# A change to a kernel

A Trainium2 kernel in Tile. Each change is traced through the code before it is run; then its result is given, and at the end why.

## The inputs

From the reference program:

~~~python
D_MODEL = 1024
BATCH = 1
SEQ = 256
DEPTH = 2
MEM_LEN = 256
RMS_EPS = 1e-6
ROPE_THETA = 500000.0
ROPE_FRACTION = 4
Q_BLOCK = 128
MOBA_HEADS = 6
MOBA_DIM = 64
MOBA_BLOCK = 256
MOBA_TOPK = 3
MOBA_Q_BLOCK = 64
DIFF_HEADS = 4
DIFF_QK_DIM = 32
DIFF_V_DIM = 64
SB_HEADS = 6
SB_DIM = 64
XATTN_HEADS = 4
XATTN_DIM = 128
MOBA_W = MOBA_HEADS * MOBA_DIM
DIFF_QK_W = DIFF_HEADS * 2 * DIFF_QK_DIM
DIFF_W = DIFF_HEADS * DIFF_V_DIM
SB_W = SB_HEADS * SB_DIM
D_MIX = MOBA_W + DIFF_W + SB_W
IN_SPLIT_SIZES = (MOBA_W, MOBA_W, MOBA_W, MOBA_W,
                  DIFF_QK_W, DIFF_QK_W, DIFF_W, DIFF_W,
                  SB_W, SB_W, SB_W, SB_W)
D_IN = 4 * MOBA_W + 2 * DIFF_QK_W + 2 * DIFF_W + 4 * SB_W
XATTN_W = XATTN_HEADS * XATTN_DIM
kernel_name = "hybrid_moba_diff_stickbreak_memxattn"
_drawn_inputs = setup_inputs
def setup_inputs(seed: int = 0) -> dict:
    key = jax.random.key(seed)
    ks = jax.random.split(key, 20)
    f32 = jnp.float32
    def w(k, shape, fan_in):
        return jax.random.normal(k, shape, f32) * (fan_in ** -0.5)
    def gain(k, shape):
        return 1.0 + 0.02 * jax.random.normal(k, shape, f32)
    offsets = jax.random.randint(ks[2], (BATCH, 1), 0, 4096, dtype=jnp.int32)
    positions = offsets + jnp.arange(SEQ, dtype=jnp.int32)[None, :]
    return {
        "x": jax.random.normal(ks[0], (BATCH, SEQ, D_MODEL), f32),
        "mem": jax.random.normal(ks[1], (BATCH, MEM_LEN, D_MODEL), f32),
        "positions": positions,
        "attn_norm_g": gain(ks[3], (DEPTH, D_MODEL)),
        "w_in": w(ks[4], (DEPTH, D_MODEL, D_IN), D_MODEL),
        "w_out": w(ks[5], (DEPTH, D_MIX, D_MODEL), D_MIX),
        "diff_lambda_q1": 0.1 * jax.random.normal(ks[6], (DEPTH, DIFF_QK_DIM), f32),
        "diff_lambda_k1": 0.1 * jax.random.normal(ks[7], (DEPTH, DIFF_QK_DIM), f32),
        "diff_lambda_q2": 0.1 * jax.random.normal(ks[8], (DEPTH, DIFF_QK_DIM), f32),
        "diff_lambda_k2": 0.1 * jax.random.normal(ks[9], (DEPTH, DIFF_QK_DIM), f32),
        "diff_head_norm_g": gain(ks[10], (DEPTH, DIFF_V_DIM)),
        "xattn_norm_g": gain(ks[11], (DEPTH, D_MODEL)),
        "mem_norm_g": gain(ks[12], (DEPTH, D_MODEL)),
        "w_xq": w(ks[13], (DEPTH, D_MODEL, XATTN_W), D_MODEL),
        "w_xkv": w(ks[14], (DEPTH, D_MODEL, 2 * XATTN_W), D_MODEL),
        "w_xo": w(ks[15], (DEPTH, XATTN_W, D_MODEL), XATTN_W),
        "final_norm_g": gain(ks[16], (D_MODEL,)),
    }
def setup_inputs(seed=0):
    import zlib
    import numpy as np
    out = dict(_drawn_inputs(seed))
    spreads = {}
    factors = {'attn_norm_g': 3.625,
     'diff_lambda_q1': 8.0,
     'diff_lambda_k1': 3.314,
     'diff_lambda_k2': 4.37,
     'diff_head_norm_g': 7.868,
     'xattn_norm_g': 8.0,
     'mem_norm_g': 8.0,
     'final_norm_g': 2.857}
    for name, (base, spread) in spreads.items():
        noise = np.random.default_rng([zlib.crc32(name.encode()), seed]).standard_normal(out[name].shape)
        drawn = base * np.exp(spread * noise) if base else spread * noise
        out[name] = __import__('jax').numpy.asarray(drawn.astype(out[name].dtype))
    for name, factor in factors.items():
        out[name] = (out[name] * factor).astype(out[name].dtype)
    return out
~~~

## The kernel

This version passes the check below.

~~~python
import math
from contextlib import ExitStack, nullcontext
import numpy as np
import concourse.bass as bass
import concourse.tile as tile
from concourse import mybir
from concourse._compat import with_exitstack
from concourse.masks import make_identity
F32 = mybir.dt.float32
R = mybir.dt.float32r
I32 = mybir.dt.int32
AF = mybir.ActivationFunctionType
OP = mybir.AluOpType
AX = mybir.AxisListType
PS = bass.MemoryType.PSUM
DEPTH = 2
KT = 8
NEG = -1.0e30
EPS = 1e-6
INV = [1.0, 0.193922758102417, 0.03760603070259094, 0.00729266507551074,
       0.001414213445968926, 0.00027424818836152554, 5.3182957344688475e-05, 1.0313385246263351e-05,
       1.0, 0.03760603070259094, 0.001414213445968926, 5.3182957344688475e-05]
_C = dict(mq=0, mk=384, mv=768, mg=1152, dq=1536, dk=1792, dv=2048, dg=2304,
          sq=2560, sk=2944, sv=3328, sg=3712)
def _r(name, a, b):
    return list(range(_C[name] + a, _C[name] + b))
IN_GROUPS = {
    "W0": _r("sq", 0, 384) + _r("sk", 0, 128),
    "M": _r("sk", 128, 384) + _r("sv", 128, 384),
    "T3": _r("mv", 0, 384) + _r("sv", 0, 128),
    "T0": _r("dq", 0, 256) + _r("dk", 0, 256),
    "T1": _r("mq", 0, 384) + _r("mk", 0, 128),
    "T2": _r("mk", 128, 384) + _r("dv", 0, 256),
    "W2": _r("sg", 0, 384) + _r("dg", 0, 128),
    "W3": _r("dg", 128, 256) + _r("mg", 0, 384),
}
OUT_ORDER = [5, 6, 7, 3, 4, 0, 1, 2]
GATE_CHUNK = {"W2": [5, 6, 7, 3], "W3": [4, 0, 1, 2]}
LAYER = [(g, i) for g in ("W2", "W3", "W0", "M", "T0", "T3", "T2", "T1", "K") for i in range(4)]
LAYER += [("O0", 0), ("O0", 1), ("O1", 0), ("O1", 1), ("O0", 2), ("O1", 2), ("O0", 3), ("O1", 3)]
LAYER += [(g, i) for g in ("XQ", "V") for i in range(4)] + [(g, i) for i in range(2) for g in ("XO0", "XO1")]
ORDER = [(l, g, i) for l in range(DEPTH) for g, i in LAYER]
N_GRAN = {"O0": 4, "O1": 4, "XQ": 4, "K": 4, "V": 4, "XO0": 2, "XO1": 2}
N_GRAN.update({g: 4 for g in IN_GROUPS})
JOB_SHARE = 900.0
SB_WAIT, SB_PACE = 8000, 9000
DIFF_WAIT, DIFF_PACE, COMBINE_WAIT = 5000, 5000, 2500
MOBA_WAIT, MOBA_PACE, MOBA_NEXT = 4000, 6000, 700
XO_AHEAD = 4
X_WAIT, PT_WAIT, ROPE_WAIT = 4500, 1500, 5500
NORM_WAIT, FIRST_NORM, DN_AFTER = 12500, 17000, 6000
GAINS = dict(attn=0, xattn=16, mem=32)
LOOKAHEAD = 5
WARM = 18
PT_LAST = 2200
MIX_NORM = 14000
RSTD_WAIT = 2900, 2900
class Trunk:
    def __init__(self, ctx, tc, xT, memT, pos, gains, gfin, lam, hng, w, out):
        self.tc, self.nc = tc, tc.nc
        self.xT, self.memT, self.pos, self.gains_d, self.gfin_d, self.lam_d, self.hng_d, self.w, self.out = (
            xT, memT, pos, gains, gfin, lam, hng, w, out)
        P = lambda name, bufs=1, **k: ctx.enter_context(tc.tile_pool(name=name, bufs=bufs, **k))
        self.const = P("const")
        self.res = P("res")
        self.act = P("act")
        self.wp = P("wp")
        self.work = P("work", 2)
        self.ps = P("ps", 8, space=PS)
        self.now, self.jobs = 0.0, []
        self.stream = ORDER
        self.loaded = {}
        self.n_loaded = 0
    def bank(self):
        return self.ps.tile([128, 512], F32, name="bank")
    def job(self, gen, after=0.0):
        j = [self.now + after, gen]
        self.jobs.append(j)
        return j
    def _step(self, j):
        try:
            pe, wait = next(j[1])
            self.now += pe
            j[0] = self.now + wait
        except StopIteration:
            self.jobs.remove(j)
    def tick(self, ns):
        self.now += ns
        done = 0.0
        for j in list(self.jobs):
            if j[0] <= self.now and done < JOB_SHARE:
                t = self.now
                self._step(j)
                done += self.now - t
    def finish(self, *js):
        for j in js:
            while j in self.jobs:
                first = min((x for x in js if x in self.jobs), key=lambda x: x[0])
                self._step(first)
    def urgent(self):
        return self.tc.high_priority(offset=400)
    def tables(self, name):
        self.tc.keep_in_program_order(self.nc.scalar.preload_act_table_set(name))
    def load_next(self, parts=1, after=None):
        nc = self.nc
        key = self.stream[self.n_loaded]
        raw = self.wp.tile([128, 1024], F32, name="wraw", bufs=5)
        hi = self.wp.tile([128, 1024], R, name="whi", bufs=6)
        lo = self.wp.tile([128, 1024], R, name="wlo", bufs=6)
        n = 1024 // parts
        for i in range(parts):
            c = slice(i * n, i * n + n)
            nc.sync.dma_start(raw[:, c], self.w[self.n_loaded][:, c])
            if after:
                after.pop(0)()
            with self.urgent() if parts > 1 else nullcontext():
                nc.scalar.activation(hi[:, c], raw[:, c], AF.Copy)
                nc.vector.tensor_tensor(lo[:, c], raw[:, c], hi[:, c].bitcast(F32), OP.subtract)
        self.loaded[key] = (hi, lo)
        self.n_loaded += 1
    def gran(self, l, g, i):
        at = self.stream.index((l, g, i))
        while self.n_loaded < min(at + 1 + LOOKAHEAD, len(self.stream)):
            self.load_next()
        hi, lo = self.loaded[l, g, i]
        return hi.rearrange("p (k n) -> p k n", k=2), lo.rearrange("p (k n) -> p k n", k=2)
    def split(self, src, hi, lo):
        self.nc.scalar.activation(hi, src, AF.Copy)
        self.nc.vector.tensor_tensor(lo, src, hi.bitcast(F32), OP.subtract)
    def constants(self):
        nc, C = self.nc, self.const
        self.ident = C.tile([128, 128], F32, name="ident")
        make_identity(nc, self.ident)
        self.identR = C.tile([128, 128], R, name="identR")
        nc.gpsimd.tensor_copy(self.identR, self.ident)
        self.ones = C.tile([128, 1], F32, name="ones")
        nc.vector.memset(self.ones, 1.0)
        tmp = C.tile([128, 256], F32, name="ctmp")
        self.cmask = C.tile([128, 384], F32, name="cmask")
        nc.gpsimd.memset(self.cmask, 0.0)
        for c in (0, 256):
            nc.gpsimd.affine_select(self.cmask[:, c:c + 128], self.cmask[:, c:c + 128], [[-1, 128]],
                                    OP.is_ge, NEG, base=0, channel_multiplier=1)
        nc.gpsimd.memset(tmp, 0.0)
        for c in (0, 128):
            nc.gpsimd.affine_select(tmp[:, c:c + 128], tmp[:, c:c + 128], [[1, 128]],
                                    OP.is_gt, NEG, base=0, channel_multiplier=-1)
        self.smask = C.tile([128, 256], R, name="smask")
        nc.gpsimd.tensor_copy(self.smask, tmp)
        tri = C.tile([128, 128], F32, name="trif")
        nc.gpsimd.memset(tri, -1.0)
        self.allm = C.tile([128, 128], R, name="allm")
        nc.gpsimd.tensor_copy(self.allm, tri)
        nc.gpsimd.affine_select(tri, tri, [[-1, 128]], OP.is_ge, 0.0, base=0, channel_multiplier=1)
        self.trim = C.tile([128, 128], R, name="trim")
        nc.gpsimd.tensor_copy(self.trim, tri)
        self.halves = C.tile([128, 2], F32, name="halves")
        nc.gpsimd.memset(self.halves, 0.0)
        nc.gpsimd.memset(self.halves[0:64, 0:1], 1.0)
        nc.gpsimd.memset(self.halves[64:128, 1:2], 1.0)
        self.hng = C.tile([128, 2], F32, name="hng")
        nc.sync.dma_start(self.hng, self.hng_d)
        posi = C.tile([128, 2], I32, name="posi")
        nc.sync.dma_start(posi, self.pos)
        self.rope_tables(posi)
    def lambdas(self):
        nc, C = self.nc, self.const
        lam = C.tile([128, 8, 32], F32, name="lamv")
        nc.sync.dma_start(lam, bass.AP(tensor=self.lam_d.tensor, offset=self.lam_d.offset,
                                         ap=[[0, 128], [1, 256]]))
        dots = C.tile([128, 4], F32, name="dots")
        scr = C.tile([128, 32], F32, name="lscr")
        for i in range(4):
            nc.vector.tensor_tensor_reduce(scr, lam[:, 2 * i], lam[:, 2 * i + 1], 1.0, 0.0, OP.mult, OP.add,
                                           accum_out=dots[:, i:i + 1])
        nc.scalar.activation(dots, dots, AF.Exp)
        self.lam = C.tile([128, 2], F32, name="lam")
        self.hg = C.tile([128, 2], F32, name="hg")
        for l in range(DEPTH):
            li = 0.8 - 0.6 * math.exp(-0.3 * l)
            nc.vector.tensor_tensor(self.lam[:, l:l + 1], dots[:, 2 * l:2 * l + 1], dots[:, 2 * l + 1:2 * l + 2],
                                    OP.subtract)
            nc.vector.tensor_scalar(self.lam[:, l:l + 1], self.lam[:, l:l + 1], li, None, OP.add)
            nc.vector.tensor_scalar(self.hg[:, l:l + 1], self.hng[:, l:l + 1], 1.0 - li, None, OP.mult)
    def rope_tables(self, posi):
        nc, C = self.nc, self.const
        V = nc.gpsimd
        sh = [128, 2, 12]
        t = lambda n, dt=F32: C.tile(sh, dt, name=n)
        inv, a, k, p = t("inv"), t("ang"), t("ak"), t("ap")
        for j, v in enumerate(INV):
            nc.gpsimd.memset(inv[:, :, j:j + 1], v)
        posf = C.tile([128, 2], F32, name="posf")
        V.tensor_copy(posf, posi)
        V.tensor_tensor(a, inv, posf[:, :, None].to_broadcast(sh), OP.mult)
        magic = 1.5 * 2.0 ** 23
        inv2pi = 1.0 / (2.0 * math.pi)
        parts, rest = [], 2.0 * math.pi
        for s in (9, 21, 33):
            c = math.floor(rest * 2.0 ** s) / 2.0 ** s
            parts.append(c)
            rest -= c
        parts.append(float(np.float32(rest)))
        kh, kl = t("akh", R), t("akl")
        V.tensor_scalar(k, a, inv2pi, None, OP.mult)
        V.tensor_copy(kh, k)
        V.tensor_tensor(kl, k, kh.bitcast(F32), OP.subtract)
        kf = t("akf")
        for q in (kh, kl):
            V.tensor_scalar(kf, q.bitcast(F32), magic, None, OP.add)
            V.tensor_scalar(kf, kf, magic, None, OP.subtract)
            if q is kh:
                V.tensor_copy(kh, kf)
            else:
                V.tensor_copy(kl, kf)
        khf = kh.bitcast(F32)
        for c in parts:
            for q in (khf, kl):
                V.tensor_scalar(p, q, c, None, OP.mult)
                V.tensor_tensor(a, a, p, OP.subtract)
        V.tensor_scalar(k, a, inv2pi, None, OP.mult)
        V.tensor_scalar(k, k, magic, None, OP.add)
        V.tensor_scalar(k, k, magic, None, OP.subtract)
        for c in parts:
            V.tensor_scalar(p, k, c, None, OP.mult)
            V.tensor_tensor(a, a, p, OP.subtract)
        hf, z, sn, cs = t("hf"), t("hz"), t("sn"), t("cs")
        V.tensor_scalar(hf, a, 0.5, None, OP.mult)
        V.tensor_tensor(z, hf, hf, OP.mult)
        for o, first in ((sn, 15), (cs, 16)):
            n = first
            f = lambda n: (-1.0) ** (n // 2) / math.factorial(n)
            V.tensor_scalar(o, z, f(n), None, OP.mult)
            while n > 3:
                n -= 2
                V.tensor_scalar(o, o, f(n), None, OP.add)
                V.tensor_tensor(o, o, z, OP.mult)
        V.tensor_scalar(sn, sn, 1.0, None, OP.add)
        V.tensor_tensor(sn, sn, hf, OP.mult)
        V.tensor_scalar(cs, cs, 1.0, None, OP.add)
        V.tensor_tensor(cs, cs, sn, OP.mult)
        V.tensor_tensor(sn, sn, sn, OP.mult)
        self.sin, self.cos = t("sinr"), t("cosr")
        V.tensor_scalar(self.sin, cs, 2.0, None, OP.mult)
        V.tensor_scalar(self.cos, sn, -2.0, 1.0, OP.mult, OP.add)
    def x_split(self, src, gcol, tagn, add=None, later=False):
        nc = self.nc
        hi, lo = [], []
        sq = self.work.tile([128, 256], F32, name="sqacc", bufs=1)
        with self.urgent():
            for k in range(KT):
                if add:
                    nc.vector.tensor_tensor(src[k], add[k], src[k], OP.add)
                g = self.gains[:, gcol + k:gcol + k + 1]
                h = self.act.tile([128, 256], R, name=f"{tagn}h{k}")
                lw = self.act.tile([128, 256], R, name=f"{tagn}l{k}")
                nc.scalar.activation(h, src[k], AF.Copy, scale=g)
                nc.vector.scalar_tensor_tensor(lw, src[k], g, h.bitcast(F32), OP.mult, OP.subtract)
                hi.append(h)
                lo.append(lw)
        def squares():
            for k in range(KT):
                if k == 0:
                    nc.scalar.activation(sq, src[k], AF.Square)
                else:
                    s = self.work.tile([128, 256], F32, name="sq")
                    nc.scalar.activation(s, src[k], AF.Square)
                    nc.vector.tensor_tensor(sq, sq, s, OP.add)
        if later:
            return hi, lo, sq, squares
        squares()
        return hi, lo, sq
    def inv_root(self, src, mul, add, n, name):
        nc = self.nc
        W = lambda k: self.work.tile([128, n], F32, name=k + name)
        ms, y, t = W("ms"), W("rs"), W("rt")
        if mul == 1.0:
            nc.vector.tensor_scalar(ms, src, add, None, OP.add)
        else:
            nc.vector.tensor_scalar(ms, src, mul, add, OP.mult, OP.add)
        nc.scalar.activation(y, ms, AF.Ln)
        nc.scalar.activation(y, y, AF.Exp, scale=-0.5)
        if n == 1:
            nc.vector.scalar_tensor_tensor(t, y, ms, y, OP.mult, OP.mult)
        else:
            nc.vector.tensor_tensor(t, y, y, OP.mult)
            nc.vector.tensor_tensor(t, t, ms, OP.mult)
        nc.vector.tensor_scalar(t, t, -0.5, 1.5, OP.mult, OP.add)
        nc.vector.tensor_tensor(y, y, t, OP.mult)
        return y
    def rstd(self, sq, r, name="x", wait=1600):
        nc = self.nc
        ps = self.bank()
        for t in range(2):
            nc.tensor.matmul(ps[:, t:t + 1], sq[:, t * 128:(t + 1) * 128], self.ones, start=True, stop=True)
        with self.urgent():
            y = r["col"] = self.inv_root(ps[:, 0:2], 1.0 / 1024, EPS, 2, name)
        yield 350, wait
        pb = self.bank()
        for t in range(2):
            nc.tensor.transpose(pb[:, t * 128:(t + 1) * 128], y[:, t:t + 1].to_broadcast([128, 128]), self.ident)
        bc = r["bc"] = self.work.tile([128, 256], F32, name="rbc" + name, bufs=1)
        with self.urgent():
            nc.vector.tensor_copy(bc, pb[:, 0:256])
        yield 220, 0
    def chunks4(self):
        banks = [self.bank() for _ in range(2)]
        return [banks[m // 2][:, (m % 2) * 256:(m % 2) * 256 + 256] for m in range(4)]
    def w_stationary(self, l, g, xs, staged=None, outs=None, ks=None, ended=None, sep=False):
        nc = self.nc
        xh, xl = xs
        n = 2 * N_GRAN[g]
        outs = outs or self.chunks4()
        ks = ks or range(n)
        if staged is None:
            staged = n
        order = [(k, m) for k in ks if k < staged for m in range(4)]
        order += [(k, m) for m in range(4) for k in ks if k >= staged]
        w = {}
        for i, (k, m) in enumerate(order):
            if k // 2 not in w:
                w[k // 2] = self.gran(l, g, k // 2)
            whi, wlo = w[k // 2]
            kk, c = k % 2, slice(m * 128, m * 128 + 128)
            kw = dict(skip_group_check=True)
            nc.tensor.matmul(outs[m], whi[:, kk, c], xh[k], start=k == 0 and (m % 2 == 0 or sep), stop=False, **kw)
            nc.tensor.matmul(outs[m], whi[:, kk, c], xl[k], start=False, stop=False, **kw)
            nc.tensor.matmul(outs[m], wlo[:, kk, c], xh[k], start=False, stop=k == n - 1, **kw)
            if k == n - 1 and ended:
                ended(m)
            if i % 4 == 3:
                self.tick(1310)
        return outs
    def t_stationary(self, l, g, xs):
        nc = self.nc
        xh, xl = xs
        outs = [self.bank() for _ in range(2)]
        for i in range(4):
            whi, wlo = self.gran(l, g, i)
            for kk in range(2):
                k = 2 * i + kk
                first, last = (k == 0), (k == 7)
                for t in range(2):
                    c = slice(t * 128, t * 128 + 128)
                    nc.tensor.matmul(outs[t], xh[k][:, c], whi[:, kk, :], start=first, stop=False)
                    nc.tensor.matmul(outs[t], xh[k][:, c], wlo[:, kk, :], start=False, stop=False)
                    nc.tensor.matmul(outs[t], xl[k][:, c], whi[:, kk, :], start=False, stop=last)
                self.tick(1310)
        return outs
    def mixed(self, l, g, xs):
        nc = self.nc
        xh, xl = xs
        a, b = self.bank(), self.bank()
        for i in range(4):
            whi, wlo = self.gran(l, g, i)
            for kk in range(2):
                k = 2 * i + kk
                first, last = (k == 0), (k == 7)
                kw = dict(skip_group_check=True)
                for m in range(2):
                    c = slice(m * 128, m * 128 + 128)
                    o = a[:, m * 256:m * 256 + 256]
                    nc.tensor.matmul(o, whi[:, kk, c], xh[k], start=first and m == 0, stop=False, **kw)
                    nc.tensor.matmul(o, whi[:, kk, c], xl[k], start=False, stop=False, **kw)
                    nc.tensor.matmul(o, wlo[:, kk, c], xh[k], start=False, stop=last, **kw)
                for t in range(2):
                    c = slice(t * 128, t * 128 + 128)
                    o = b[:, t * 256:t * 256 + 256]
                    nc.tensor.matmul(o, xh[k][:, c], whi[:, kk, 256:512], start=first and t == 0, stop=False, **kw)
                    nc.tensor.matmul(o, xh[k][:, c], wlo[:, kk, 256:512], start=False, stop=False, **kw)
                    nc.tensor.matmul(o, xl[k][:, c], whi[:, kk, 256:512], start=False, stop=last, **kw)
                self.tick(1310)
        return a, b
    def memory_split(self, l):
        nc = self.nc
        mem = []
        for j in range(2):
            raw = self.wp.tile([128, 4, 256], F32, name="wraw", bufs=5)
            nc.sync.dma_start(raw, self.memT[:, 4 * j:4 * j + 4, :])
            mem += [raw[:, i, :] for i in range(4)]
        mh, ml, sq = self.x_split(mem, GAINS["mem"] + 8 * l, "m")
        self.mem, self.mr = (mh, ml), {}
        self.mjob = self.job(self.rstd(sq, self.mr, "m", 6000), 28000)
    def memory_k(self, l):
        self.xk = self.act.tile([128, 4, 256], F32, name="xkT", bufs=1)
        outs = self.w_stationary(l, "K", self.mem)
        self.finish(self.mjob)
        for m in range(4):
            self.nc.vector.tensor_tensor(self.xk[:, m, :], outs[m], self.mr["bc"], OP.mult)
    def memory_v(self, l, t):
        nc = self.nc
        if t == 0:
            self.xv = self.act.tile([128, 2, 512], F32, name="xv", bufs=1)
        out = self.bank()
        mh, ml = self.mem
        c = slice(t * 128, t * 128 + 128)
        for k in range(8):
            whi, wlo = self.gran(l, "V", k // 2)
            nc.tensor.matmul(out, mh[k][:, c], whi[:, k % 2, :], start=k == 0, stop=False)
            nc.tensor.matmul(out, mh[k][:, c], wlo[:, k % 2, :], start=False, stop=False)
            nc.tensor.matmul(out, ml[k][:, c], whi[:, k % 2, :], start=False, stop=k == 7)
            self.tick(650)
        r = self.mr["col"][:, t:t + 1]
        with self.urgent():
            nc.scalar.activation(self.xv[:, t, 0:256], out[:, 0:256], AF.Copy, scale=r)
            nc.vector.tensor_scalar(self.xv[:, t, 256:512], out[:, 256:512], r, None, OP.mult)
    def rope(self, x, heads, d, r2, at):
        nc = self.nc
        xv = x.rearrange("p t (h d) -> p t h d", d=d)
        sh = [128, 2, heads, r2]
        x1, x2 = xv[:, :, :, 0:r2], xv[:, :, :, r2:2 * r2]
        c = self.cos[:, :, None, at:at + r2].to_broadcast(sh)
        s = self.sin[:, :, None, at:at + r2].to_broadcast(sh)
        T = lambda n: self.work.tile([128, 2, heads, r2], F32, name=n, tag=f"{n}", bufs=1)
        t1, t2, t3, t4 = T("rp1"), T("rp2"), T("rp3"), T("rp4")
        V = nc.vector
        V.tensor_tensor(t1, x1, c, OP.mult)
        V.tensor_tensor(t2, x2, s, OP.mult)
        V.tensor_tensor(t3, x2, c, OP.mult)
        V.tensor_tensor(t4, x1, s, OP.mult)
        V.tensor_tensor(x1, t1, t2, OP.subtract)
        V.tensor_tensor(x2, t3, t4, OP.add)
    def score_banks(self, qa, ka, qb, kb):
        a, b = self.bank(), self.bank()
        near = lambda ps, q, k: self.nc.tensor.matmul(ps[:, 0:128], q[:, 0:128], k[:, 0:128], start=True, stop=True)
        far = lambda ps, q, k: self.nc.tensor.matmul(ps[:, 128:384], q[:, 128:256], k, start=True, stop=True)
        near(a, qa, ka)
        far(b, qb, kb)
        far(a, qa, ka)
        near(b, qb, kb)
        return a, b
    def numerators(self, ps, scale):
        nc = self.nc
        s = self.work.tile([128, 512], F32, name="prob", bufs=4)
        m = self.work.tile([128, 2], F32, name="mx", bufs=4)
        for t, c in ((0, slice(0, 128)), (1, slice(128, 384))):
            nc.vector.tensor_tensor_reduce(s[:, c], ps[:, c], self.cmask[:, c], 1.0, -3.0e38, OP.add, OP.max,
                                           accum_out=m[:, t:t + 1])
        nc.vector.tensor_scalar(m, m, -scale, None, OP.mult)
        sm = self.work.tile([128, 2], F32, name="sum", bufs=4)
        for t, c in ((0, slice(0, 128)), (1, slice(128, 384))):
            nc.scalar.activation(s[:, c], s[:, c], AF.Exp, bias=m[:, t:t + 1], scale=scale,
                                 accum_out=sm[:, t:t + 1])
        nc.vector.reciprocal(sm, sm)
        return s, sm
    def p_transposed(self, p):
        nc = self.nc
        ps = self.bank()
        for b in range(3):
            nc.tensor.transpose(ps[:, b * 128:b * 128 + 128], p[:, b * 128:b * 128 + 128], self.ident)
        pt = self.work.tile([128, 512], F32, name="pt", bufs=4)
        nc.scalar.activation(pt[:, 0:384], ps[:, 0:384], AF.Copy)
        return pt
    def pv(self, v, pts):
        nc = self.nc
        o = self.bank()
        for j in range(2):
            nc.tensor.matmul(o[64 * j:64 * j + 64, 0:256], v(j, 0), pts[j][:, 0:256], start=True, stop=False)
        for j in range(2):
            nc.tensor.matmul(o[64 * j:64 * j + 64, 128:256], v(j, 1), pts[j][:, 256:384], start=False, stop=True)
        return o[:, 0:256]
    def split_merged(self, c):
        i = OUT_ORDER.index(c)
        h = self.act.tile([128, 256], R, name=f"xh{i}")
        lw = self.act.tile([128, 256], R, name=f"xl{i}")
        self.split(self.gate[c], h, lw)
        return h, lw
    def stick_banks(self, qa, ka, qb, kb):
        nc = self.nc
        a, b = self.bank(), self.bank()
        kw = dict(skip_group_check=True)
        near = lambda ps, q, k, s: nc.tensor.matmul(ps[:, 0:256], k[:, 0:128], q, start=s, stop=False, **kw)
        far = lambda ps, q, k, s: nc.tensor.matmul(ps[:, 256:384], k[:, 128:256], q[:, 128:256], start=s, stop=False,
                                                   **kw)
        far(a, qa, ka, True)
        near(b, qb, kb, True)
        near(a, qa, ka, False)
        far(b, qb, kb, False)
        for ps in (a, b):
            diagonal = ps.rearrange("p (b c) -> p b c", c=256)[:, :, 0:128]
            nc.tensor.matmul(diagonal, self.identR, self.smask, start=False, stop=True, **kw)
        return a, b
    def softplus(self, ps):
        nc = self.nc
        z = ps[:, 0:384]
        W = lambda n, dt=F32: self.work.tile([128, 384], dt, name=n)
        e, y, r, hi, lo = W("sbe"), W("sby"), W("sbr"), W("sbh", R), W("sbl", R)
        nc.scalar.activation(e, z, AF.Abs)
        nc.scalar.activation(e, e, AF.Exp, scale=-1.0)
        nc.scalar.activation(y, e, AF.Ln, bias=1.0)
        nc.scalar.activation(r, y, AF.Exp, scale=-1.0)
        nc.vector.scalar_tensor_tensor(r, e, 1.0, r, OP.add, OP.mult)
        nc.vector.scalar_tensor_tensor(r, r, -1.0, y, OP.add, OP.add)
        nc.vector.scalar_tensor_tensor(e, z, 0.0, r, OP.max, OP.add)
        self.split(e, hi, lo)
        return ps, hi, lo
    def stick_weights(self, ps, hi, lo):
        nc = self.nc
        kw = dict(skip_group_check=True)
        z = ps[:, 0:384]
        for p in (hi, lo):
            nc.tensor.matmul(z, self.trim, p, start=False, stop=False, **kw)
            nc.tensor.matmul(ps[:, 128:256], self.allm, p[:, 256:384], start=False, stop=p is lo, **kw)
        w = self.work.tile([128, 512], F32, name="pt", bufs=4)
        nc.scalar.activation(w[:, 0:384], z, AF.Exp)
        return w
    def mixer(self, l):
        nc = self.nc
        xh, xl, sq, squares = self.x_split(self.h, GAINS["attn"] + 8 * l, "x", self.add, True)
        if l:
            squares()
        xs, nr = (xh, xl), {}
        A = lambda shape, n, bufs=1: self.act.tile(shape, F32, name=n, bufs=bufs)
        self.gate = {}
        def gates(g, outs):
            for m, c in enumerate(GATE_CHUNK[g]):
                self.gate[c] = A([128, 256], f"gate{c}")
                nc.vector.tensor_tensor(self.gate[c], outs[m], nr["bc"], OP.mult)
                nc.scalar.activation(self.gate[c], self.gate[c], AF.Silu)
        def norm():
            yield from self.rstd(sq, nr, wait=RSTD_WAIT[l])
            self.tables("silu_and_others")
            yield 0, max(0.0, t2 - self.now)
            gates("W2", o2)
        njob = self.job(norm(), MIX_NORM if l else FIRST_NORM)
        t2 = self.now + 10500
        o2 = self.chunks4()
        self.w_stationary(l, "W2", xs, outs=o2)
        if l == 0:
            squares()
        o3 = self.chunks4()
        self.w_stationary(l, "W3", xs, outs=o3)
        self.finish(njob)
        gates("W3", o3)
        col, bc = nr["col"], nr["bc"]
        self.tables("natural_log_exp_and_others")
        self.memory_split(l)
        sqk = [A([128, 256], f"sqk{i}") for i in range(6)]
        outs = self.w_stationary(l, "W0", xs)
        if l == 0:
            self.lambdas()
        for m in range(4):
            if m < 3:
                nc.vector.scalar_tensor_tensor(sqk[m], outs[m], 0.125, bc, OP.mult, OP.mult)
            else:
                nc.vector.tensor_tensor(sqk[m], outs[m], bc, OP.mult)
        a, b = self.mixed(l, "M", xs)
        for m in range(2):
            nc.vector.tensor_tensor(sqk[4 + m], a[:, m * 256:m * 256 + 256], bc, OP.mult)
        sv = A([128, 2, 256], "sv")
        for t in range(2):
            nc.scalar.activation(sv[:, t, :], b[:, t * 256:t * 256 + 256], AF.Copy, scale=col[:, t:t + 1])
        def token(g, name):
            outs = self.t_stationary(l, g, xs)
            r = A([128, 2, 512], name)
            for t in range(2):
                nc.scalar.activation(r[:, t, :], outs[t], AF.Copy, scale=col[:, t:t + 1])
            return r
        tok = {}
        def sb_v(h, t):
            if h < 2:
                return tok["t3"][:, t, 384 + 64 * h:448 + 64 * h]
            return sv[:, t, 64 * h - 128:64 * h - 64]
        def sb(c):
            qk = [x[64 * j:64 * j + 64] for j in range(2) for x in (sqk[c], sqk[3 + c])]
            z = [self.softplus(ps) for ps in self.stick_banks(*qk)]
            yield 1070, SB_WAIT
            w = [self.stick_weights(*x) for x in z]
            yield 1070, PT_WAIT
            o = self.pv(lambda j, t: sb_v(2 * c + j, t), w)
            nc.vector.tensor_tensor(self.gate[5 + c], o, self.gate[5 + c], OP.mult)
            yield 720, 0
        jobs = [self.job(sb(c), 1500 + SB_PACE * i) for i, c in enumerate((1, 2, 0))]
        def transposed(x, blocks, dst):
            for j in range(0, len(blocks), 2):
                ps = self.bank()
                for b in range(2):
                    for t in range(2):
                        nc.tensor.transpose(ps[:, b * 256 + t * 128:b * 256 + t * 128 + 128],
                                            x[:, t, blocks[j + b] * 128:blocks[j + b] * 128 + 128], self.ident)
                nc.scalar.activation(dst[j // 2], ps, AF.Copy)
                yield 440, 0
        t0 = token("T0", "tq")
        self.rope(t0, 16, 32, 4, 8)
        dT = [A([128, 512], f"dT{i}") for i in range(2)]
        pm = self.work.tile([128, 8], F32, name="dsum")
        tj = self.job(transposed(t0, [0, 1, 2, 3], dT), ROPE_WAIT)
        def diff(h, before):
            self.finish(tj)
            qk = []
            for i in range(2):
                s = 2 * h + i
                cb, r = s // 4, 32 * (s % 4)
                qk += [x[r:r + 32, cb * 256:cb * 256 + 256] for x in dT]
            (p1, r1), (p2, r2) = [self.numerators(ps, 32 ** -0.5) for ps in self.score_banks(*qk)]
            yield 760, DIFF_WAIT
            nc.vector.tensor_scalar(r2, r2, self.lam[:, l:l + 1], None, OP.mult)
            for t, cc in ((0, slice(0, 128)), (1, slice(128, 384))):
                nc.vector.tensor_scalar(p2[:, cc], p2[:, cc], r2[:, t:t + 1], None, OP.mult)
                nc.vector.scalar_tensor_tensor(p1[:, cc], p1[:, cc], r1[:, t:t + 1], p2[:, cc],
                                               OP.mult, OP.subtract)
            yield 0, COMBINE_WAIT
            dpt[h] = self.p_transposed(p1)
            yield 330, PT_WAIT
            if h % 2 == 0:
                return
            self.finish(before)
            c = h // 2
            o = self.pv(lambda j, t: tok["t2"][:, t, 256 + 64 * (2 * c + j):320 + 64 * (2 * c + j)],
                        [dpt[2 * c], dpt[2 * c + 1]])
            q2 = self.work.tile([128, 256], F32, name="sq")
            nc.scalar.activation(q2, o, AF.Square)
            g = self.gate[3 + c]
            nc.vector.scalar_tensor_tensor(g, o, self.hg[:, l:l + 1], g, OP.mult, OP.mult)
            yield 720, 2000
            sums = self.bank()
            for t in range(2):
                nc.tensor.matmul(sums[:, 2 * t:2 * t + 2], q2[:, t * 128:t * 128 + 128], self.halves,
                                 start=True, stop=True)
            nc.vector.tensor_copy(pm[:, 4 * c:4 * c + 4], sums[:, 0:4])
            yield 350, 0
        def diff_norm():
            self.finish(*dj[:4])
            y = self.inv_root(pm, 1.0 / 64, EPS, 8, "d")
            yb = self.work.tile([128, 512], F32, name="prob", bufs=4)
            nc.vector.tensor_copy(yb.rearrange("p (i d) -> p i d", d=64), y[:, :, None].to_broadcast([128, 8, 64]))
            yield 0, 4000
            pb = self.bank()
            for i in range(4):
                nc.tensor.transpose(pb[:, i * 128:i * 128 + 128], yb[:, i * 128:i * 128 + 128], self.ident)
            for c in range(2):
                g = self.gate[3 + c]
                nc.vector.tensor_tensor(g, pb[:, c * 256:c * 256 + 256], g, OP.mult)
            yield 440, 0
        tok["t3"] = token("T3", "t3")
        dpt, dj = {}, []
        for h in range(4):
            dj.append(self.job(diff(h, dj[-1] if h else None), 1000 + DIFF_PACE * h))
        t2 = tok["t2"] = token("T2", "t2")
        self.rope(t2[:, :, 0:256], 4, 64, 8, 0)
        t1 = token("T1", "tq")
        self.rope(t1, 8, 64, 8, 0)
        mT = [A([128, 512], f"mT{i}") for i in range(3)]
        tj2 = self.job(transposed(t1, [0, 1, 2, 3], mT[0:2]), ROPE_WAIT)
        tj3 = self.job(transposed(t2, [0, 1], mT[2:3]), ROPE_WAIT)
        blk = lambda i: mT[i // 2][:, (i % 2) * 256:(i % 2) * 256 + 256]
        def moba(c):
            self.finish(tj2, tj3)
            qk = [x[64 * j:64 * j + 64] for j in range(2) for x in (blk(c), blk(3 + c))]
            ps = []
            for b in self.score_banks(*qk):
                p, r = self.numerators(b, 0.125)
                for t, cc in ((0, slice(0, 128)), (1, slice(128, 384))):
                    nc.vector.tensor_scalar(p[:, cc], p[:, cc], r[:, t:t + 1], None, OP.mult)
                ps.append(p)
            yield 760, MOBA_WAIT
            pts = []
            for j in range(2):
                pts.append(self.p_transposed(ps[j]))
                yield 330, (PT_LAST if j else MOBA_NEXT)
            o = self.pv(lambda j, t: tok["t3"][:, t, 64 * (2 * c + j):64 * (2 * c + j) + 64], pts)
            nc.vector.tensor_tensor(self.gate[c], o, self.gate[c], OP.mult)
            yield 640, 0
        mj = [self.job(moba(c), 8500 + MOBA_PACE * c) for c in range(3)]
        dj.append(self.job(diff_norm(), DN_AFTER))
        self.memory_k(l)
        self.finish(*jobs)
        ms = [self.split_merged(c) for c in OUT_ORDER[:3]]
        outs = [self.chunks4() for _ in range(2)]
        xs = [m[0] for m in ms], [m[1] for m in ms]
        def out_part(n, ks, staged):
            self.w_stationary(l, f"O{n}", xs, outs=outs[n], ks=ks, staged=staged)
        def more(cs):
            for c in cs:
                a, b = self.split_merged(c)
                xs[0].append(a)
                xs[1].append(b)
        out_part(0, range(0, 3), None)
        out_part(1, range(0, 3), None)
        self.finish(*dj)
        more(OUT_ORDER[3:5])
        out_part(0, range(3, 5), None)
        out_part(1, range(3, 5), None)
        self.finish(*mj)
        more(OUT_ORDER[5:])
        out_part(0, range(5, 8), 6)
        out_part(1, range(5, 8), 6)
        self.add = outs[0] + outs[1]
    def cross(self, l):
        nc = self.nc
        xh, xl, sq = self.x_split(self.h, GAINS["xattn"] + 8 * l, "x", self.add)
        nr = {}
        njob = self.job(self.rstd(sq, nr), NORM_WAIT)
        scale = 128 ** -0.5
        oh, ol, have_v = {}, {}, []
        def head(h, outs):
            q = self.work.tile([128, 256], F32, name="xq")
            with self.urgent():
                nc.vector.tensor_tensor(q, outs[h], nr["bc"], OP.mult)
            yield 0, 900 + 400 * h
            ps = self.bank()
            for t in range(2):
                nc.tensor.matmul(ps[:, t * 256:t * 256 + 256], q[:, t * 128:t * 128 + 128], self.xk[:, h, :],
                                 start=True, stop=True)
            mx = self.work.tile([128, 2], F32, name="mx", bufs=4)
            p = self.work.tile([128, 512], F32, name="prob", bufs=4)
            sm = self.work.tile([128, 2], F32, name="sum", bufs=4)
            with self.urgent():
                nc.vector.tensor_reduce(mx, ps.rearrange("p (t k) -> p t k", t=2), AX.X, OP.max)
                nc.vector.tensor_scalar(mx, mx, -scale, None, OP.mult)
                for t in range(2):
                    c = slice(t * 256, t * 256 + 256)
                    nc.scalar.activation(p[:, c], ps[:, c], AF.Exp, bias=mx[:, t:t + 1], scale=scale,
                                         accum_out=sm[:, t:t + 1])
                nc.vector.reciprocal(sm, sm)
                for t in range(2):
                    c = slice(t * 256, t * 256 + 256)
                    nc.vector.tensor_scalar(p[:, c], p[:, c], sm[:, t:t + 1], None, OP.mult)
            yield 860, X_WAIT
            pp = self.bank()
            for t in range(2):
                for k in range(2):
                    nc.tensor.transpose(pp[:, k * 256 + t * 128:k * 256 + t * 128 + 128],
                                        p[:, t * 256 + k * 128:t * 256 + k * 128 + 128], self.ident)
            pt = self.work.tile([128, 512], F32, name="pt", bufs=4)
            with self.urgent():
                nc.scalar.activation(pt, pp, AF.Copy)
            yield 440, PT_WAIT
            while not have_v:
                yield 0, 500
            po = self.bank()
            for k in range(2):
                nc.tensor.matmul(po[:, 0:256], self.xv[:, k, h * 128:h * 128 + 128], pt[:, k * 256:k * 256 + 256],
                                 start=k == 0, stop=k == 1)
            oh[h] = self.act.tile([128, 256], R, name=f"xh{h}")
            ol[h] = self.act.tile([128, 256], R, name=f"xl{h}")
            with self.urgent():
                self.split(po[:, 0:256], oh[h], ol[h])
            yield 860, 0
        outs = self.chunks4()
        self.w_stationary(l, "XQ", (xh, xl), outs=outs)
        self.memory_v(l, 0)
        self.finish(njob)
        hj = [self.job(head(h, outs)) for h in range(4)]
        for j in hj:
            self._step(j)
        self.memory_v(l, 1)
        have_v.append(True)
        if l == DEPTH - 1:
            return self.last_products(l, hj, oh, ol)
        outs = [self.chunks4() for _ in range(2)]
        for h in range(4):
            self.finish(*hj[:min(4, h + XO_AHEAD)])
            for n in range(2):
                self.w_stationary(l, f"XO{n}", (oh, ol), outs=outs[n], ks=[h])
        self.add = outs[0] + outs[1]
    def last_products(self, l, hj, oh, ol):
        nc = self.nc
        out = [[self.bank() for _ in range(2)] for _ in range(2)]
        gain = self.wp.tile([128, 1024], F32, name="wraw", bufs=5)
        nc.sync.dma_start(gain, bass.AP(tensor=self.gfin_d.tensor, offset=self.gfin_d.offset, ap=[[0, 128], [1, 1024]]))
        y = [self.wp.tile([128, 1024], F32, name="wraw", bufs=5) for _ in range(2)]
        ss = self.work.tile([128, 4], F32, name="ssq", bufs=1)
        for t in range(2):
            for n in range(2):
                for k in range(4):
                    nc.tensor.matmul(out[t][n][:, k * 128:k * 128 + 128],
                                     self.h[4 * n + k][:, t * 128:t * 128 + 128], self.ident,
                                     start=k == 0, stop=False, skip_group_check=True)
                self.tick(860)
        self.finish(*hj)
        for t in range(2):
            r = slice(t * 128, t * 128 + 128)
            for n in range(2):
                c = slice(n * 512, n * 512 + 512)
                for h in range(4):
                    whi, wlo = self.gran(l, f"XO{n}", h // 2)
                    kw = dict(start=False, skip_group_check=True)
                    nc.tensor.matmul(out[t][n], oh[h][:, r], whi[:, h % 2, :], stop=False, **kw)
                    nc.tensor.matmul(out[t][n], oh[h][:, r], wlo[:, h % 2, :], stop=False, **kw)
                    nc.tensor.matmul(out[t][n], ol[h][:, r], whi[:, h % 2, :], stop=h == 3, **kw)
                with self.urgent():
                    s = self.work.tile([128, 512], F32, name="prob", bufs=4)
                    nc.scalar.activation(s, out[t][n], AF.Square, scale=1.0 / 32, accum_out=ss[:, 2 * t + n:2 * t + n + 1])
                    nc.vector.tensor_tensor(y[t][:, c], out[t][n], gain[:, c], OP.mult)
                    if n == 0:
                        nc.vector.tensor_scalar(ss[:, 2 * t:2 * t + 1], ss[:, 2 * t:2 * t + 1], EPS, None, OP.add)
            with self.urgent():
                q = self.inv_root(ss[:, 2 * t + 1:2 * t + 2], 1.0, ss[:, 2 * t:2 * t + 1], 1, f"f{t}")
                nc.scalar.activation(y[t][:, 0:512], y[t][:, 0:512], AF.Copy, scale=q)
                nc.vector.tensor_scalar(y[t][:, 512:1024], y[t][:, 512:1024], q, None, OP.mult)
            for c in (slice(512, 1024), slice(0, 512)):
                nc.sync.dma_start(self.out[t, :, c], y[t][:, c])
    def run(self):
        nc = self.nc
        nc.scalar.preload_act_table_set("natural_log_exp_and_others")
        warm = self.const.tile([128, 256], R, name="warm")
        nc.vector.memset(warm.bitcast(F32), 0.0)
        h = self.res.tile([128, KT, 256], F32, name="h")
        self.gains = self.const.tile([128, 48], F32, name="gains")
        nc.sync.dma_start(self.gains, self.gains_d)
        x = lambda a, b: lambda: nc.sync.dma_start(h[:, a:b, :], self.xT[:, a:b, :])
        none = lambda: None
        x(0, 1)()
        self.load_next(2, [x(1, 2), x(2, 4)])
        self.load_next(2, [none, x(4, 6)])
        self.load_next(2, [none, x(6, 8)])
        self.load_next(2)
        self.h = [h[:, k, :] for k in range(KT)]
        self.constants()
        with self.tc.manual_schedule(engines={mybir.EngineType.PE}):
            idle = self.bank()
            for i in range(WARM):
                nc.tensor.matmul(idle[:, 0:256], warm[:, 0:128], warm, start=True, stop=True)
            self.body(h)
    def body(self, h):
        nc = self.nc
        self.add = None
        for l in range(DEPTH):
            self.mixer(l)
            self.cross(l)
@with_exitstack
def trunk_kernel(ctx: ExitStack, tc: tile.TileContext, *args):
    Trunk(ctx, tc, *args).run()
def _layout(inp):
    f = lambda n: np.asarray(inp[n])
    tr = lambda a: np.ascontiguousarray(a.T.reshape(KT, 128, 256).transpose(1, 0, 2))
    d = {"xT": tr(f("x")[0]), "memT": tr(f("mem")[0]),
         "pos": np.ascontiguousarray(f("positions")[0].reshape(2, 128).T)}
    cols = []
    for n in ("attn_norm_g", "xattn_norm_g", "mem_norm_g"):
        cols += [f(n)[l].reshape(KT, 128).T for l in range(DEPTH)]
    d["gains"] = np.ascontiguousarray(np.concatenate(cols, axis=1))
    d["gfin"] = f("final_norm_g").reshape(1, 1024)
    d["lam"] = np.ascontiguousarray(np.stack(
        [f("diff_lambda_" + n)[l] for l in range(DEPTH) for n in ("q1", "k1", "q2", "k2")]))
    g = f("diff_head_norm_g")
    d["hng"] = np.ascontiguousarray(np.concatenate([g, g], axis=1).T)
    def tiles(m, rows=None):
        k = m.shape[0] // 128
        m = m.reshape(k, 128, -1)
        if rows is not None:
            m = m[rows]
        return m.reshape(k // 2, 2, 128, -1).transpose(0, 2, 1, 3).reshape(k // 2, 128, 1024)
    t = {}
    for l in range(DEPTH):
        w = f("w_in")[l]
        for g in IN_GROUPS:
            t[l, g] = tiles(w[:, IN_GROUPS[g]])
        wo, wxo, wkv = f("w_out")[l], f("w_xo")[l], f("w_xkv")[l]
        for n in range(2):
            t[l, f"O{n}"] = tiles(wo[:, 512 * n:512 * n + 512], OUT_ORDER)
            t[l, f"XO{n}"] = tiles(wxo[:, 512 * n:512 * n + 512])
        t[l, "XQ"] = tiles(f("w_xq")[l])
        t[l, "K"], t[l, "V"] = tiles(wkv[:, 0:512]), tiles(wkv[:, 512:1024])
    d["w"] = np.stack([t[l, g][i] for l, g, i in ORDER])
    return d
_INS = ["xT", "memT", "pos", "gains", "gfin", "lam", "hng", "w"]
def kernel(**inputs):
    import concourse.bacc as bacc
    from concourse.bass_utils import run_bass_kernel_spmd
    d = _layout(inputs)
    nc = bacc.Bacc("TRN2", target_bir_lowering=False, num_devices=1)
    args = [nc.dram_tensor(f"in_{n}_dram", d[n].shape, mybir.dt.from_np(d[n].dtype), kind="ExternalInput").ap()
            for n in _INS]
    args.append(nc.dram_tensor("out_0_dram", (2, 128, 1024), F32, kind="ExternalOutput").ap())
    with tile.TileContext(nc) as tc:
        trunk_kernel(tc, *args)
    r = run_bass_kernel_spmd(nc, [{f"in_{n}_dram": d[n] for n in _INS}], core_ids=[0])
    return np.asarray(r.results[0]["out_0_dram"]).reshape(1, 256, 1024)
~~~

## The check

Each version is built for the chip and then run in the instruction-level simulator with its race detector on. The run must end, and the outputs must be finite and agree with the reference within bounds. A version can fail by a data race, a semaphore race, a deadlock, NaN or inf, wrong values, a read of memory that it has not written, or a refusal by the build. The simulator fills memory that was never written with NaN and refuses most reads of bytes that still belong to an earlier tile. Tile gives a tile its slot at its first write; tiles of one tag take their slots in the order in which the code first writes them, while other ready work may be reordered; a deadlock over slots is found when the kernel is built.

## Change 1, to the kernel above

~~~diff
--- before.py
+++ after.py
@@ -42,18 +42,20 @@
 ORDER = [(l, g, i) for l in range(DEPTH) for g, i in LAYER]
 N_GRAN = {"O0": 4, "O1": 4, "XQ": 4, "K": 4, "V": 4, "XO0": 2, "XO1": 2}
 N_GRAN.update({g: 4 for g in IN_GROUPS})
-JOB_SHARE = 900.0
+JOB_SHARE = 1200.0
 SB_WAIT, SB_PACE = 8000, 9000
 DIFF_WAIT, DIFF_PACE, COMBINE_WAIT = 5000, 5000, 2500
 MOBA_WAIT, MOBA_PACE, MOBA_NEXT = 4000, 6000, 700
 XO_AHEAD = 4
 X_WAIT, PT_WAIT, ROPE_WAIT = 4500, 1500, 5500
-NORM_WAIT, FIRST_NORM, DN_AFTER = 12500, 17000, 6000
+NORM_WAIT, FIRST_NORM, DN_AFTER = 12500, 10000, 6000
 GAINS = dict(attn=0, xattn=16, mem=32)
 LOOKAHEAD = 5
-WARM = 18
+WARM = 15
 PT_LAST = 2200
 MIX_NORM = 14000
+HALVED = 5
+SQ_WAIT = 6000
 RSTD_WAIT = 2900, 2900
 class Trunk:
     def __init__(self, ctx, tc, xT, memT, pos, gains, gfin, lam, hng, w, out):
@@ -121,7 +123,7 @@
     def gran(self, l, g, i):
         at = self.stream.index((l, g, i))
         while self.n_loaded < min(at + 1 + LOOKAHEAD, len(self.stream)):
-            self.load_next()
+            self.load_next(2 if self.n_loaded < HALVED else 1)
         hi, lo = self.loaded[l, g, i]
         return hi.rearrange("p (k n) -> p k n", k=2), lo.rearrange("p (k n) -> p k n", k=2)
     def split(self, src, hi, lo):
@@ -518,6 +520,9 @@
                 nc.vector.tensor_tensor(self.gate[c], outs[m], nr["bc"], OP.mult)
                 nc.scalar.activation(self.gate[c], self.gate[c], AF.Silu)
         def norm():
+            if l == 0:
+                squares()
+                yield 0, SQ_WAIT
             yield from self.rstd(sq, nr, wait=RSTD_WAIT[l])
             self.tables("silu_and_others")
             yield 0, max(0.0, t2 - self.now)
@@ -526,8 +531,6 @@
         t2 = self.now + 10500
         o2 = self.chunks4()
         self.w_stationary(l, "W2", xs, outs=o2)
-        if l == 0:
-            squares()
         o3 = self.chunks4()
         self.w_stationary(l, "W3", xs, outs=o3)
         self.finish(njob)
@@ -737,6 +740,12 @@
             with self.urgent():
                 self.split(po[:, 0:256], oh[h], ol[h])
             yield 860, 0
+        if l == DEPTH - 1:
+            big = [self.act.tile([128, 4, 256], R, name=n, tag=n) for n in ("t2", "t3")]
+            hh = [big[k // 4][:, k % 4, :] for k in range(KT)]
+            hl = [self.act.tile([128, 256], R, name=f"hl{k}", tag=f"gate{k}") for k in range(KT)]
+            for k in range(KT):
+                self.split(self.h[k], hh[k], hl[k])
         outs = self.chunks4()
         self.w_stationary(l, "XQ", (xh, xl), outs=outs)
         self.memory_v(l, 0)
@@ -747,14 +756,14 @@
         self.memory_v(l, 1)
         have_v.append(True)
         if l == DEPTH - 1:
-            return self.last_products(l, hj, oh, ol)
+            return self.last_products(l, hj, oh, ol, hh, hl)
         outs = [self.chunks4() for _ in range(2)]
         for h in range(4):
             self.finish(*hj[:min(4, h + XO_AHEAD)])
             for n in range(2):
                 self.w_stationary(l, f"XO{n}", (oh, ol), outs=outs[n], ks=[h])
         self.add = outs[0] + outs[1]
-    def last_products(self, l, hj, oh, ol):
+    def last_products(self, l, hj, oh, ol, hh, hl):
         nc = self.nc
         out = [[self.bank() for _ in range(2)] for _ in range(2)]
         gain = self.wp.tile([128, 1024], F32, name="wraw", bufs=5)
@@ -764,10 +773,11 @@
         for t in range(2):
             for n in range(2):
                 for k in range(4):
-                    nc.tensor.matmul(out[t][n][:, k * 128:k * 128 + 128],
-                                     self.h[4 * n + k][:, t * 128:t * 128 + 128], self.ident,
-                                     start=k == 0, stop=False, skip_group_check=True)
-                self.tick(860)
+                    for p in (hh, hl):
+                        nc.tensor.matmul(out[t][n][:, k * 128:k * 128 + 128],
+                                         p[4 * n + k][:, t * 128:t * 128 + 128], self.identR,
+                                         start=k == 0 and p is hh, stop=False, skip_group_check=True)
+                self.tick(430)
         self.finish(*hj)
         for t in range(2):
             r = slice(t * 128, t * 128 + 128)
@@ -798,12 +808,13 @@
         nc.vector.memset(warm.bitcast(F32), 0.0)
         h = self.res.tile([128, KT, 256], F32, name="h")
         self.gains = self.const.tile([128, 48], F32, name="gains")
-        nc.sync.dma_start(self.gains, self.gains_d)
         x = lambda a, b: lambda: nc.sync.dma_start(h[:, a:b, :], self.xT[:, a:b, :])
         none = lambda: None
-        x(0, 1)()
-        self.load_next(2, [x(1, 2), x(2, 4)])
-        self.load_next(2, [none, x(4, 6)])
+        def first():
+            nc.sync.dma_start(self.gains, self.gains_d)
+            x(0, 1)()
+        self.load_next(2, [first, x(1, 2)])
+        self.load_next(2, [x(2, 4), x(4, 6)])
         self.load_next(2, [none, x(6, 8)])
         self.load_next(2)
         self.h = [h[:, k, :] for k in range(KT)]
~~~

### Trace

1. Hunks in order.
 - `JOB_SHARE` 900 to 1200, `FIRST_NORM` 17000 to 10000, `WARM` 18 to 15: emission order of jobs, and fewer idle matmuls.
 - `HALVED`, `SQ_WAIT` are new. `gran` loads in two parts while `n_loaded < 5`: tags `wraw`, `whi`, `wlo`.
 - In layer 0 `squares()` moves from after W2 into `norm()`: tags `sqacc`, `sq`.
 - In `cross`, last layer: `big` on act tags `t2`, `t3`; `hl` on `gate0..7`; eight splits of `self.h`.
 - `last_products` multiplies `hh`, `hl` by `identR` into the four `out` banks; ticks become 430.
 - `run` reorders the `gains` and x DMAs.

2. DMA reordering: is any part of `h` or `gains` left unloaded? `self.load_next(2, [first, x(1, 2)])` pops `first` at i=0, giving gains and slice 0:1, then 1:2 at i=1. The second call gives 2:4 and 4:6, the third `none` and 6:8. Slices 0..8 are covered once. `self.gains` is a tile created before `first` runs, and `x_split` reads it later in the code, so Tile has the dependence. Closed.

3. Halved load: four tiles are loaded in `run`. The first `gran` has at=0 and bound 6; it loads index 4 with parts=2 (columns 0:512, 512:1024) and index 5 whole. Index 4 takes the fifth `wraw` slot of 5 and the fifth `whi`/`wlo` of 6, so nothing is waited for. Both halves are written before `gran` returns.

4. Are the squares emitted before `rstd` reads `sq`? W2 has 32 pairs (k, m) with a tick of 1310 each fourth, eight ticks. The job is due at 10000, so the eighth tick (10480) runs `squares()`, then `yield 0, SQ_WAIT` gives 16480. W3 ticks: 11790, 13100, 14410, 15720, 17030. At 17030 `rstd` emits its two matmuls, now 17380, next due 20280. Ticks 18690 and 20000 miss; 21310 emits the transposes, now 21530. `self.finish(njob)` then runs the tables step and `gates("W2", o2)`. W2 is complete by then, and `nr["bc"]` exists. Square is emitted in program code before the silu preload, and Ln/Exp of `inv_root` also precede it. The Trainium skill's ScalarE table page warns that a function missing from the active set gives wrong values without a fault; Square already runs in `cross` under the natural_log set and Silu still follows its preload, so no function moves to another set. Banks: idle, two, two and at most two transient.

5. `JOB_SHARE`: can a job now reach a name not yet set? The dangerous reads are `tok["t3"]` in `sb(0)` and `tok["t2"]` in `diff(1)`. Take 0 at the creation of the sb jobs; `mjob` is then due at about 7040.
 - T0: tick 2 (2620) sb1 scores, now 3690, due 11690. Tick 5 (7620) mjob 350. Tick 7 (10590) sb2 scores, due 19660. Tick 8 (12970) sb1 weights, now 14040.
 - T3: tick 1 (15350) mjob 220 and sb1 pv 720. Tick 4 (20220) sb2 weights 1070; 1070 < 1200, so sb0 scores run in that tick too, now 22360, due 30360. Tick 5 sb2 pv and a transpose; tick 6 another transpose. T3 ends at 29200.
 - T2: tick 1 (30510) sb0 weights and diff0 scores; tick 2 sb0 pv. `tok["t3"]` was set at 29200, before it.
 - diff1 scores come at 35680, its combine at 42770, due 45270. T2 ends at 44080 and sets `tok["t2"]`. diff1's transpose comes in T1 and its pv after 47220. Both names exist.

6. Does stepping two jobs per tick exhaust banks, with PE held to program order? At 20220 sb2's last use of its banks is emitted before sb0's scores, and sb1's have gone. At 10590 sb1 and sb2 hold two each, with the two token banks: six. Diff scores take two more, whose readers are emitted in the same step. In `prob`, diff1 and diff2 hold four; at T1's first tick (45390) diff1's transposes are emitted before diff3 takes two. `pt`: dpt0 plus later ones stay under four, as sb0's pair is consumed at 33650, before dpt0 at 40370. No cycle.

7. Nested `finish` inside `tick` iterates a copy of the list: could an exhausted job be stepped and removed twice? `diff` finishes `tj` and its predecessor, `moba` finishes `tj2`, `tj3`, `diff_norm` finishes `dj[:4]`; all were appended earlier, so the copy visited them already. No second removal.

8. Heads in `cross`: 860 < 1200 permits two heads per tick in `memory_v`. Tags `mx`, `prob`, `sum`, `pt` have four slots for four heads; each head's banks are read in its own step. `xq` has two slots, but `head(2)`'s write waits only on `head(0)`'s score matmul; that matmul depends on no later q. `have_v` is appended before the remaining `finish`.

9. New tiles on old tags. `[128, 4, 256]` R is 4096 bytes, the same as `[128, 2, 512]` F32; `gate` is 1024 bytes in both. Do earlier holders ever release? Layer 1's `t2` ends with diff's pv and the transposes; `t3` with sb and moba pv; the gates with `split_merged`. All are emitted inside `mixer` before `cross(1)`. No later code allocates these tags. Default tags must follow `name`, since `x_split` writes sixteen live tiles from two variables with one buffer.

10. Is `self.h` current when split? `x_split(..., self.add)` does `src[k] = add[k] + src[k]` in `cross` first; nothing writes `self.h` afterwards. `split` writes each `hh[k]` slice by ScalarE as R, then `hl[k]` by VectorE from `hi.bitcast(F32)`; both inputs start at partition 0, so the quadrant hazard does not arise. All 8 indices are written before any read.

11. PSUM accumulation in `last_products`. For t=0, n=0: k=0, `hh` has start=True and clears the bank's bits; k=0, `hl` adds on columns 0:128. For k=1, `hh` has start=False on columns 128:256 with clear bits, so it overwrites; `hl` adds. k=3 likewise fills 384:512. The Trainium skill's PSUM page states exactly this: first_mm clears the whole bank, later columns overwrite where clear. t=1, n=1 reads `p[4..7]` columns 128:256 into its own bank. XO products follow with start=False and add. `hh` [128,128] is stationary and `identR` moving, both R; the output is token by feature, as before. The hi/lo pair carries the residual near fp32. Shorter ticks only leave more to `self.finish(*hj)`, with four held banks and transient ones.

12. Weighing: no fault met. The riskiest new access is `hh`/`hl` in the slots of `t2`, `t3` and the gates; it is closed by the last readers in `mixer`, `self.finish(*dj)` and `more(OUT_ORDER[5:])`, emitted before `cross`. The remaining doubt is a slot order shifted by `JOB_SHARE` late in the mixer, traced only partly. The forecast is a pass.

Verdict before the run: it passes the check (chance of passing: 88 in 100).

### Result

The version passed the check.

## Why change 1 passed

A near version read memory that it had not written, or went out of bounds:

~~~text
RuntimeError: Attempt to read data for sbuf tensor h_76 (id: 7) accessed memory that's uninitialized
~~~

From that version to this one (the hunks that bear on the fault; 9 others are left out):

~~~diff
--- before.py
+++ after.py
@@ -805,5 +815,5 @@
             x(0, 1)()
         self.load_next(2, [first, x(1, 2)])
-        self.load_next(2, [none, x(4, 6)])
+        self.load_next(2, [x(2, 4), x(4, 6)])
         self.load_next(2, [none, x(6, 8)])
         self.load_next(2)
~~~

Input coverage is where this edit could most easily have broken. `load_next(2, ...)` pops one callable from its list per half, so the three calls that carry lists have six places, one of them `none`. In the passing version these hold `first` (gains and `x(0, 1)`), `x(1, 2)`, `x(2, 4)`, `x(4, 6)`, `none`, `x(6, 8)`: the eight k-slices of `h`, each loaded once. `self.load_next(2, [x(2, 4), x(4, 6)])` is the line that keeps it right.

The near version has `[none, x(4, 6)]` there, so no DMA loads `h[:, 2:4, :]`. `x_split` loops over all `KT` slices and reads `src[2]` by `nc.scalar.activation(h, src[k], AF.Copy, scale=g)`. The message names sbuf tensor `h_76`, matching `name="h"`; the slice and reading instruction are not in it, so `src[2]` is the likely first one. The rule is from the check: never-written bytes hold NaN and most reads of them are refused, as here. Tile orders accesses that exist but cannot supply a missing load. In the original kernel `x(2, 4)` stood in the first call's list.

The new `hh`/`hl` reads in the tags of `t2`, `t3` and the gates also hold: their last readers are emitted in `mixer`, before `cross`.

On a chip. No chip run of this version is shown, and a pass in the simulator leaves that open.

The trace in hindsight. Step 2 decided it: it counted the popped callables against the eight slices and found each loaded once, which is exactly what the near version breaks. The recounts agree: squares at 10480, `rstd` at 17030 and 21310, `mjob` due 7040, T3 ending at 29200, T2 at 44080. Step 9's "Default tags must follow `name`" is an inference about the builder, drawn from the sixteen live tiles. Step 12 ranked `hh`/`hl` above the load lists as riskiest, and its closing lines leave out `self.finish(*mj)`, though step 9 counted the moba reads of `t3`. The pass settles, for the simulator, its doubt about slot order under the new `JOB_SHARE`.

To carry over. When a change redistributes loads among lists of callables, list every slice of the destination and the one call that loads it: automatic ordering cannot supply a transfer that was dropped.
